# A change to a kernel

A Trainium2 kernel in Tile for eight cores. Each change is traced through the code before it is run; then its result is given, and at the end why.

## The inputs

From the reference program:

~~~python
D_MODEL = 1024
BATCH = 1
SEQ = 512
DEPTH = 1
CHUNK = 64
Q_BLOCK = 128
EPS = 1e-6
FOX_HEADS = 4
FOX_DIM = 128
GDN_HEADS = 4
GDN_DK = 128
GDN_DV = 128
GDN_CONV = 4
SB_HEADS = 4
SB_DIM = 128
MEM_TOKENS = 256
MEM_HEADS = 4
MEM_DIM = 128
D_FF = 2816
FFN_CONV = 3
N_BRANCH = 3
FOX_W = FOX_HEADS * FOX_DIM
GDN_KW = GDN_HEADS * GDN_DK
GDN_VW = GDN_HEADS * GDN_DV
SB_W = SB_HEADS * SB_DIM
MEM_W = MEM_HEADS * MEM_DIM
IN_SPLITS = (
    FOX_W, FOX_W, FOX_W, FOX_HEADS,
    GDN_KW, GDN_KW, GDN_VW, GDN_HEADS, GDN_HEADS, GDN_VW,
    SB_W, SB_W, SB_W,
    N_BRANCH * D_MODEL,
)
N_IN = sum(IN_SPLITS)
kernel_name = "hybrid_fox_gdn_stickbreak_encoder"
~~~

The reference program's inputs, by name, type and shape, before any split over the cores:

~~~text
x: bfloat16 [1, 512, 1024]
mem: bfloat16 [1, 256, 1024]
norm_mix: bfloat16 [1, 1024]
w_in: bfloat16 [1, 1024, 8204]
fox_fbias: bfloat16 [1, 4]
fox_qnorm: bfloat16 [1, 128]
fox_knorm: bfloat16 [1, 128]
gdn_conv: bfloat16 [1, 4, 1536]
gdn_a_log: bfloat16 [1, 4]
gdn_dt_bias: bfloat16 [1, 4]
gdn_onorm: bfloat16 [1, 128]
gate_bias: bfloat16 [1, 3072]
w_oa: bfloat16 [1, 512, 1024]
w_ob: bfloat16 [1, 512, 1024]
w_oc: bfloat16 [1, 512, 1024]
w_out: bfloat16 [1, 1024, 1024]
norm_xq: bfloat16 [1, 1024]
norm_mem: bfloat16 [1, 1024]
w_mq: bfloat16 [1, 1024, 512]
w_mkv: bfloat16 [1, 1024, 1024]
mq_norm: bfloat16 [1, 128]
mk_norm: bfloat16 [1, 128]
w_mo: bfloat16 [1, 512, 1024]
norm_ffn: bfloat16 [1, 1024]
w_up: bfloat16 [1, 1024, 5632]
ffn_conv: bfloat16 [1, 3, 5632]
ffn_conv_b: bfloat16 [1, 5632]
w_down: bfloat16 [1, 2816, 1024]
~~~

## The kernel

This version passes the check below.

~~~python
import math
from contextlib import ExitStack
import concourse.bass as bass
import concourse.tile as tile
from concourse import mybir
BF = mybir.dt.bfloat16
HF = mybir.dt.float16
F32 = mybir.dt.float32
AF = mybir.ActivationFunctionType
ALU = mybir.AluOpType
AX = mybir.AxisListType
P = 128
NEG = -1.0e30
EPS = 1e-6
G8 = [list(range(8))]
def input_shard_spec():
    return {}
def kernel(tc, ins, outs):
    nc = tc.nc
    out = outs[0]
    pid = nc.partition_id()
    hd = pid // 2
    eta = pid % 2
    hi = pid // 4
    NOSYNC = mybir.DependencyInfo(mybir.DependencyClass.NoSync, mybir.DependencyReason.DATA)
    epoch = {"load": None, "ops": []}
    def table(name):
        ld = nc.scalar.preload_act_table_set(name)
        for o in epoch["ops"]:
            tc.add_manual_dep(ld.ins, o.ins.name, NOSYNC, reason="act table order")
        if epoch["load"] is not None:
            tc.add_manual_dep(ld.ins, epoch["load"].ins.name, NOSYNC, reason="act table order")
        epoch["load"] = ld
        epoch["ops"] = []
    def act(out_, in_, func, **kw):
        i = nc.scalar.activation(out_, in_, func, **kw)
        if func in (AF.Exp, AF.Ln, AF.Silu):
            tc.add_manual_dep(i.ins, epoch["load"].ins.name, NOSYNC, reason="act table order")
            epoch["ops"].append(i)
        return i
    with tc.sbuf_pool(name="wts", bufs=1) as wp, tc.sbuf_pool(name="keep", bufs=1) as kp, \
            tc.psum_pool(name="psum", bufs=1) as pp:
        ph = ExitStack()
        w1p = ph.enter_context(tc.sbuf_pool(name="w1", bufs=1))
        sp = ph.enter_context(tc.sbuf_pool(name="one", bufs=1))
        tmpp = ph.enter_context(tc.sbuf_pool(name="tmp", bufs=1))
        g4p = ph.enter_context(tc.sbuf_pool(name="g4", bufs=10))
        cnt = [0]
        def T(shape, dt, name, tag=None):
            return sp.tile(shape, dt, name=name, tag=tag or name)
        def K(shape, dt, name):
            return kp.tile(shape, dt, name=name, tag=name)
        ptag = ["g"]
        PB = {"g": 3, "a": 2, "b": 2, "m": 1}
        TB = {"g": 8, "a": 3, "b": 3, "m": 3}
        def TMP(shape, dt, name):
            return tmpp.tile(shape, dt, name=name, tag="t" + ptag[0], bufs=TB[ptag[0]])
        def PS(shape, dt=F32, tag=None):
            cnt[0] += 1
            t = tag or ptag[0]
            return pp.tile(shape, dt, name=f"ps{cnt[0]}", tag="ps" + t, bufs=PB[t])
        def mm(o, l, r, start, stop):
            return nc.tensor.matmul(o, l, r, start=start, stop=stop)
        def fl(ap):
            return ap.rearrange("p a b -> p (a b)")
        table("natural_log_exp_and_others")
        xin = ins["x"][0]
        xt = []
        for i in range(4):
            t = TMP([P, 1024], BF, f"xt{i}")
            (nc.sync if i % 2 == 0 else nc.scalar).dma_start(out=t[:], in_=xin[i * 128:(i + 1) * 128, :])
            xt.append(t)
        rmap = {}
        def mkrows(name):
            r = T([P, P], BF, name)
            nc.vector.memset(r[:], 0.0)
            return r, [0]
        def addrows(rr, name, src, n):
            r, nx = rr
            r0 = nx[0]
            rmap[name] = (rr, r0)
            nx[0] += n
            nc.sync.dma_start(out=r[r0:r0 + n, :], in_=src)
        rN = mkrows("rowsN")
        rA = mkrows("rowsA")
        rB = mkrows("rowsB")
        rC = mkrows("rowsC")
        rM = mkrows("rowsM")
        FW = [128, 128, 96]
        addrows(rN, "norm_mix", ins["norm_mix"][0].rearrange("(k p) -> k p", p=128), 8)
        gcv = ins["gdn_conv"][0]
        w_in = ins["w_in"][0]
        qn = [0]
        late = []
        def wload(name, src, shape, eng=None, pool=None):
            t = (pool or wp).tile(shape, BF, name=name, tag=name)
            e = eng or nc.sync
            late.append(e.dma_start(out=t[:], in_=src))
            return t
        def wcols(name, off, n=128, eng=None):
            return wload(name, w_in[:, off].rearrange("(k p) c -> p k c", p=128), [P, 8, n], eng, w1p)
        S_ = nc.sync
        wvv = w1p.tile([P, 8, 268], BF, name="wvv", tag="wvv")
        S_.dma_start(out=wvv[:, :, 256:260], in_=w_in[:, 1536:1540].rearrange("(k p) c -> p k c", p=128))
        S_.dma_start(out=wvv[:, :, 260:268], in_=w_in[:, 3076:3084].rearrange("(k p) c -> p k c", p=128))
        addrows(rA, "ck", gcv[:, bass.ds(hd * 128 + 512, 128)], 4)
        wgk = wcols("wgk", bass.ds(hd * 128 + 2052, 128))
        addrows(rA, "cq", gcv[:, bass.ds(hd * 128, 128)], 4)
        addrows(rA, "cv", gcv[:, bass.ds(hd * 128 + 1024, 128)], 4)
        sc3 = T([P, 3], BF, "sc3")
        S_.dma_start(out=sc3[:, 0:1], in_=ins["fox_fbias"][0:1, bass.ds(hd, 1)].to_broadcast([P, 1]))
        S_.dma_start(out=sc3[:, 1:2], in_=ins["gdn_dt_bias"][0:1, bass.ds(hd, 1)].to_broadcast([P, 1]))
        S_.dma_start(out=sc3[:, 2:3], in_=ins["gdn_a_log"][0:1, bass.ds(hd, 1)].to_broadcast([P, 1]))
        wgq = wcols("wgq", bass.ds(hd * 128 + 1540, 128))
        wgv = wcols("wgv", bass.ds(hd * 128 + 2564, 128))
        addrows(rB, "fkn", ins["fox_knorm"][:, :], 1)
        addrows(rB, "fqn", ins["fox_qnorm"][:, :], 1)
        addrows(rB, "onorm", ins["gdn_onorm"][:, :], 1)
        wfk = wcols("wfk", bass.ds(hd * 128 + 512, 128), eng=S_)
        wfq = wcols("wfq", bass.ds(hd * 128, 128), eng=S_)
        S_.dma_start(out=wvv[:, :, 0:128], in_=w_in[:, bass.ds(hd * 128 + 1024, 128)].rearrange("(k p) c -> p k c", p=128))
        S_.dma_start(out=wvv[:, :, 128:256], in_=w_in[:, bass.ds(hd * 128 + 4620, 128)].rearrange("(k p) c -> p k c", p=128))
        wsk = wcols("wsk", bass.ds(hd * 128 + 4108, 128), eng=S_)
        wsq = wcols("wsq", bass.ds(hd * 128 + 3596, 128), eng=S_)
        addrows(rC, "mqn", ins["mq_norm"][:, :], 1)
        addrows(rC, "gb", ins["gate_bias"][0].rearrange("(b d) -> b d", b=3)[:, bass.ds(pid * 128, 128)], 3)
        addrows(rC, "norm_xq", ins["norm_xq"][0].rearrange("(k p) -> k p", p=128), 8)
        addrows(rC, "norm_ffn", ins["norm_ffn"][0].rearrange("(k p) -> k p", p=128), 8)
        addrows(rM, "norm_mem", ins["norm_mem"][0].rearrange("(k p) -> k p", p=128), 8)
        addrows(rM, "mkn", ins["mk_norm"][:, :], 1)
        memt = T([P, 1024], BF, "memt")
        S_.dma_start(out=memt[:], in_=ins["mem"][0, bass.ds(eta * 128, 128), :])
        wmkv = w1p.tile([P, 8, 256], BF, name="wmkv", tag="wmkv")
        mkv = ins["w_mkv"][0]
        S_.dma_start(out=wmkv[:, :, 0:128], in_=mkv[:, bass.ds(hd * 128, 128)].rearrange("(k p) c -> p k c", p=128))
        S_.dma_start(out=wmkv[:, :, 128:256], in_=mkv[:, bass.ds(hd * 128 + 512, 128)].rearrange("(k p) c -> p k c", p=128))
        wg = [wcols(f"wg{b}", bass.ds(pid * 128 + 5132 + b * 1024, 128), eng=S_) for b in range(3)]
        wgz = wcols("wgz", bass.ds(hd * 128 + 3084, 128))
        fcr = K([8, 352], BF, "fcr")
        for half in range(2):
            S_.dma_start(out=fcr[3 * half:3 * half + 3, :], in_=ins["ffn_conv"][0][:, bass.ds(pid * 352 + half * 2816, 352)])
            S_.dma_start(out=fcr[6 + half:7 + half, :], in_=ins["ffn_conv_b"][:, bass.ds(pid * 352 + half * 2816, 352)])
        wob = [wload(n, ins[n][0].rearrange("(k p) c -> p k c", p=128), [P, 4, 1024], S_) for n in ("w_oa", "w_oc", "w_ob")]
        wob = [wob[0], wob[2], wob[1]]
        wout = wp.tile([P, 8, 1024], BF, name="wout", tag="wout")
        for h in range(2):
            late.append(S_.dma_start(out=wout[:, :, h * 512:(h + 1) * 512], in_=ins["w_out"][0, :, h * 512:(h + 1) * 512].rearrange("(k p) c -> p k c", p=128)))
        early = late[-1:]
        xm = K([64, 1024], BF, "xm")
        for e in range(2):
            S_.dma_start(out=xm[e * 32:(e + 1) * 32, :], in_=xin[bass.ds(pid * 64 + e, 32, step=2), :])
        wmq = wload("wmq", ins["w_mq"][0].rearrange("(k p) c -> p k c", p=128), [P, 8, 512], S_)
        early.append(late[-1])
        ptag[0] = "g"
        idh = K([P, P], HF, "idh")
        idb = K([P, P], BF, "idb")
        onesb = K([P, P], BF, "onesb")
        ones32 = K([P, P], F32, "ones32")
        onesh = T([P, P], HF, "onesh")
        nonesh = T([P, P], HF, "nonesh")
        nc.vector.memset(onesh[:], 1.0)
        nc.vector.memset(onesb[:], 1.0)
        nc.vector.memset(ones32[:], 1.0)
        nc.vector.memset(nonesh[:], -1.0)
        epsc = K([P, 1], F32, "epsc")
        nc.vector.memset(epsc[:], EPS)
        lnsc = K([P, 1], F32, "lnsc")
        nc.vector.memset(lnsc[:], -0.5 * math.log(128.0))
        mhalf = T([P, 8], F32, "mhalf")
        nc.vector.memset(mhalf[:], -0.5)
        zo = T([P, 2], F32, "zo")
        nc.vector.memset(zo[:, 0:1], 0.0)
        nc.vector.memset(zo[:, 1:2], 1.0)
        ysend = T([P, 2, 8, 32], HF, "ysend")
        ys1 = T([P, 8, 64], HF, "ys1")
        zb = T([P, 512], BF, "zb")
        nc.vector.memset(zb[:], 0.0)
        def asel(o, i, pat, base, cm, op, fill):
            nc.gpsimd.affine_select(out=o, in_=i, pattern=pat, compare_op=op, fill=fill, base=base, channel_multiplier=cm)
        asel(idh[:], onesh[:], [[-1, P]], 0, 1, ALU.is_equal, 0.0)
        nc.vector.tensor_copy(idb[:], idh[:])
        colt = {}
        def mkcols(nm, rr, tg):
            n = rr[1][0]
            cps = PS([P, n], BF, tg)
            nc.tensor.transpose(cps[:], rr[0][0:n, :], idb[0:n, 0:n])
            ct = K([P, n], F32, nm)
            nc.vector.tensor_copy(ct[:], cps[:])
            colt[id(rr)] = ct
        mkcols("colsN", rN, "g")
        fcc = K([P, 3, 8], F32, "fcc")
        def col(name, j=0, n=1):
            rr, r0 = rmap[name]
            return colt[id(rr)][:, r0 + j:r0 + j + n]
        def exchange(dst, src, stream, pat, repeat=False):
            with tc.collective(replica_groups=G8, shared_outs=[dst], sems=1, stream=stream) as cc:
                (recv,) = cc.sems
                if repeat:
                    cc.remote_dma_broadcast_einops(dst, src, remote_sem=recv, repeat=pat)
                else:
                    cc.remote_dma_broadcast_einops(dst, src, remote_sem=recv, rearrange=pat)
                cc.wait_inc(recv, 16, acquire=[dst])
        ssx = T([P, 5], F32, "ssx")
        rx = T([P, 5], F32, "rx")
        hTp = T([P, 8, 516], HF, "hT")
        nc.vector.memset(hTp[:, :, 0:4], 0.0)
        hT = hTp[:, :, 4:516]
        junk = T([P, 1024], BF, "junk")
        junk2 = T([P, 1024], BF, "junk2")
        def rowrms(src, idx):
            if idx in (1, 3):
                nc.vector.scalar_tensor_tensor(junk2[:], src, 1.0, src, op0=ALU.mult, op1=ALU.mult, accum_out=ssx[:, idx:idx + 1])
            else:
                act(junk[:], src, AF.Square, accum_out=ssx[:, idx:idx + 1])
            nc.vector.tensor_scalar(rx[:, idx:idx + 1], ssx[:, idx:idx + 1], 1.0 / 1024, EPS, op0=ALU.mult, op1=ALU.add)
            return nc.gpsimd.tensor_tensor(rx[:, idx:idx + 1], rx[:, idx:idx + 1], mhalf[:, 0:1], op=ALU.pow)
        for i in range(4):
            lastpow = rowrms(xt[i][:], i)
            xn = TMP([P, 1024], HF, f"xn{i}")
            nc.vector.tensor_scalar(xn[:], xt[i][:], rx[:, i:i + 1], None, op0=ALU.mult)
            tp = PS([P, 8, 128], HF)
            for k in range(8):
                nc.tensor.transpose(tp[:, k, :], xn[:, k * 128:(k + 1) * 128], idh[:])
            for k in range(3):
                nc.scalar.activation(hT[:, k, i * 128:(i + 1) * 128], tp[:, k, :], AF.Copy, scale=col("norm_mix", k))
            nc.vector.tensor_tensor(hT[:, 3:8, i * 128:(i + 1) * 128], tp[:, 3:8, :], col("norm_mix", 3, 5).unsqueeze(2).to_broadcast([P, 5, 128]), op=ALU.mult)
        def proj(w, my=False, half=None):
            n = 512 if half is None else 256 + half
            n = 256 if my else n
            ps = PS([P, n])
            for k in range(8):
                if my:
                    rhs = hTp[:, k, bass.ds(eta + 4, 256, step=2)]
                elif half is not None:
                    rhs = hTp[:, k, bass.ds(eta * 256 + (4 - half), n)]
                else:
                    rhs = hT[:, k, :]
                mm(ps[:], w[:, k, 0:128], rhs, k == 0, k == 7)
            return ps
        wps = PS([P, 512], F32, "m")
        for i in range(16):
            mm(wps[:], zb[:, 0:128], zb[:], True, True)
        mkcols("colsA", rA, "g")
        with tc.issue_after(lastpow.ins):
            nc.gpsimd.memset(ys1[:], 0.0)
            U32 = T([P, P], F32, "U32")
            asel(U32[:], ones32[:], [[1, P]], 0, -1, ALU.is_ge, 0.0)
            U16 = T([P, P], HF, "U16")
            asel(U16[:], onesh[:], [[1, P]], 0, -1, ALU.is_ge, 0.0)
            gmask = T([P, P], BF, "gmask")
            asel(gmask[:], zb[:, 0:P], [[1, P]], 0, -1, ALU.is_ge, NEG)
            sbmask = T([P, P], BF, "sbmask")
            asel(sbmask[:], zb[:, 0:P], [[1, P]], 0, -1, ALU.is_gt, NEG)
            ntri = T([P, P], HF, "ntri")
            asel(ntri[:], nonesh[:], [[-1, P]], 0, 1, ALU.is_gt, 0.0)
            fmask = T([P, 512], BF, "fmask")
            for e in range(2):
                asel(fmask[:, e * 256:(e + 1) * 256], zb[:, 0:256], [[-1, 256]], e, 2, ALU.is_ge, NEG)
            m16 = T([P, P], HF, "m16")
            moff = T([P, P], HF, "moff")
            asel(moff[:].rearrange("p (a b) -> p a b", a=8), onesh[:].rearrange("p (a b) -> p a b", a=8), [[16, 8], [0, 16]], 0, -1, ALU.is_gt, 0.0)
            asel(m16[:], onesh[:], [[1, P]], 0, -1, ALU.is_gt, 0.0)
            nc.gpsimd.tensor_tensor(m16[:], m16[:], moff[:], op=ALU.subtract)
        diag = {}
        for nm in ("ck", "cq", "cv"):
            d = T([P, 4, P], BF, f"dg{nm}")
            with tc.issue_after(lastpow.ins):
                nc.gpsimd.tensor_tensor(d[:], idb[:].unsqueeze(1).to_broadcast([P, 4, P]), col(nm, 0, 4).unsqueeze(2).to_broadcast([P, 4, P]), op=ALU.mult)
            for j in range(4):
                diag[nm, j] = d[:, j, :]
        def silu_(dst, ps, n, eng=None):
            c = TMP([P, n], HF, "slc")
            nc.vector.tensor_scalar(c[:], ps, -60.0, None, op0=ALU.max)
            e = TMP([P, n], F32, "sle")
            act(e[:], c[:], AF.Exp, scale=-1.0)
            act(e[:], e[:], AF.Ln, bias=1.0)
            sg = TMP([P, n], HF, "slg")
            act(sg[:], e[:], AF.Exp, scale=-1.0)
            (eng or nc.vector).tensor_tensor(dst, c[:], sg[:], op=ALU.mult)
        def gconv(w, nm):
            ps = proj(w, half=3)
            pad = T([P, 259], HF, "p" + nm)
            nc.vector.tensor_copy(pad[:], ps[:])
            p2 = PS([P, 256])
            for j in range(4):
                mm(p2[:], diag[nm, j], pad[:, j:j + 256], j == 0, j == 3)
            r = T([P, 256], HF, "c" + nm)
            silu_(r[:], p2[:], 256, nc.gpsimd if nm == "cv" else None)
            return r
        vtok = T([P, 4, 256], HF, "vtok")
        smalls = T([P, 4, 12], F32, "smalls")
        sps_ = PS([P, 4, 12])
        for b in range(4):
            for k in range(8):
                mm(sps_[:, b, :], hT[:, k, b * 128:(b + 1) * 128], wvv[:, k, 256:268], k == 0, k == 7)
        nc.vector.tensor_copy(smalls[:], sps_[:])
        def chan_rstd(src, n, name, scale, bias2, dt=F32):
            sq = TMP([P, n], BF, name + "_sq")
            nc.scalar.activation(sq[:], src, AF.Square)
            ss = PS([P, n])
            mm(ss[:], onesb[:], sq[:], True, True)
            r = TMP([P, n], F32, name + "_ln")
            act(r[:], ss[:], AF.Ln, scale=scale, bias=epsc[:])
            r2 = TMP([P, n], dt, name + "_rs")
            act(r2[:], r[:], AF.Exp, scale=-0.5, bias=(0.0 if bias2 is None else bias2))
            return r2
        ckT = gconv(wgk, "ck")
        scf = T([P, 3], F32, "scf")
        nc.vector.tensor_copy(scf[:], sc3[:])
        ea = T([P, 1], F32, "ea")
        act(ea[:], scf[:, 2:3], AF.Exp)
        sm = T([P, 4, 3], F32, "sm")
        nc.vector.tensor_copy(sm[:], smalls[:, :, bass.ds(hd, 3, step=4)])
        y = T([P, 3, 4], F32, "y")
        nc.vector.tensor_scalar(y[:, 0, :], sm[:, :, 0], scf[:, 0:1], -1.0, op0=ALU.add, op1=ALU.mult)
        nc.vector.tensor_scalar(y[:, 1, :], sm[:, :, 1], -1.0, None, op0=ALU.mult)
        nc.vector.tensor_scalar(y[:, 2, :], sm[:, :, 2], scf[:, 1:2], None, op0=ALU.add)
        yab = T([P, 12], F32, "yab")
        yf = fl(y[:])
        nc.scalar.activation(yab[:], yf, AF.Abs)
        act(yab[:], yab[:], AF.Exp, scale=-1.0)
        act(yab[:], yab[:], AF.Ln, bias=1.0)
        spv = T([P, 3, 4], F32, "spv")
        nc.vector.scalar_tensor_tensor(fl(spv[:]), yf, 0.0, yab[:], op0=ALU.max, op1=ALU.add)
        beta = T([P, 2], F32, "beta")
        act(beta[:], spv[:, 1, bass.ds(eta * 2, 2)], AF.Exp, scale=-1.0)
        g = T([P, 2], F32, "g")
        nc.vector.tensor_scalar(g[:], spv[:, 2, bass.ds(eta * 2, 2)], ea[:], -1.0, op0=ALU.mult, op1=ALU.mult)
        tot = T([P, 4], F32, "tot")
        nc.vector.memset(tot[:, 0:1], 0.0)
        for n in range(1, 4):
            nc.vector.tensor_tensor(tot[:, n:n + 1], tot[:, n - 1:n], spv[:, 0, n - 1:n], op=ALU.add)
        Uf = T([P, 4, 128], F32, "Uf")
        for n in range(4):
            nc.gpsimd.tensor_scalar(Uf[:, n, :], U32[:], spv[:, 0, n:n + 1], tot[:, n:n + 1], op0=ALU.mult, op1=ALU.add)
        ghl = T([P, 2, 2], F32, "ghl")
        gh16 = T([P, 2], HF, "gh16")
        nc.vector.tensor_copy(gh16[:], g[:])
        nc.vector.tensor_copy(ghl[:, 0, :], gh16[:])
        nc.vector.tensor_tensor(ghl[:, 1, :], g[:], ghl[:, 0, :], op=ALU.subtract)
        Ug = TMP([P, 2, 2, 128], HF, "Ug")
        for n in range(2):
            for i in range(2):
                nc.vector.tensor_scalar(Ug[:, i, n, :], U16[:], ghl[:, i, n:n + 1], None, op0=ALU.mult)
        gps = PS([P, 4])
        mm(gps[:, 0:2], U32[:], g[:], True, True)
        mm(gps[:, 2:4], ones32[:], g[:], True, True)
        gc = T([P, 4], F32, "gc")
        nc.vector.tensor_copy(gc[:], gps[:])
        ngc = T([P, 2], F32, "ngc")
        nc.vector.tensor_scalar(ngc[:], gc[:, 0:2], -1.0, None, op0=ALU.mult)
        egc = T([P, 4], F32, "egc")
        act(egc[:], gc[:], AF.Exp)
        egl = egc[:, 2:4]
        etl = T([P, 2], F32, "etl")
        nc.vector.tensor_tensor(etl[:], gc[:, 2:4], gc[:, 0:2], op=ALU.subtract)
        act(etl[:], etl[:], AF.Exp)
        rk = chan_rstd(ckT[:], 256, "rk", 1.0, None, HF)
        kT = T([P, 2, 128], HF, "kT")
        nc.vector.tensor_tensor(fl(kT[:]), ckT[:], rk[:], op=ALU.mult)
        rps = PS([P, 2, 128])
        for n in range(2):
            for i in range(2):
                mm(rps[:, n, :], onesh[:], Ug[:, i, n, :], i == 0, False)
            mm(rps[:, n, :], idb[:], gmask[:], False, True)
        decT = T([P, 2, 128], HF, "decT")
        for n in range(2):
            act(decT[:, n, :], rps[:, n, :], AF.Exp, bias=ngc[:, n:n + 1])
        eps_ = PS([P, 256])
        for i in range(2):
            mm(eps_[:], onesh[:], fl(Ug[:, i, :, :]), i == 0, i == 1)
        expg = T([P, 256], F32, "expg")
        act(expg[:], eps_[:], AF.Exp)
        ptag[0] = "a"
        cqT = gconv(wgq, "cq")
        ptag[0] = "g"
        rq = chan_rstd(cqT[:], 256, "rq", 1.0, lnsc[:], HF)
        qT = T([P, 256], HF, "qT")
        nc.gpsimd.tensor_tensor(qT[:], cqT[:], rq[:], op=ALU.mult)
        qg = T([P, 256], HF, "qg")
        nc.gpsimd.tensor_tensor(qg[:], qT[:], expg[:], op=ALU.mult)
        kk = PS([P, 2, 128])
        for n in range(2):
            mm(kk[:, n, :], kT[:, n, :], kT[:, n, :], True, True)
        AT = T([P, 2, 128], HF, "AT")
        for n in range(2):
            nc.vector.scalar_tensor_tensor(AT[:, n, :], kk[:, n, :], beta[:, n:n + 1], decT[:, n, :], op0=ALU.mult, op1=ALU.mult)
        def bc(t):
            return t[:].unsqueeze(1).to_broadcast([P, 2, 128])
        def G4(name):
            return g4p.tile([P, 2, 128], HF, name=name, tag="g")
        AT16, NT = G4("AT16"), G4("NT")
        nc.vector.tensor_tensor(AT16[:], AT[:], bc(m16), op=ALU.mult)
        nc.vector.tensor_tensor(NT[:], AT[:], bc(moff), op=ALU.mult)
        evc = [0]
        def evac(dst, src):
            evc[0] += 1
            if evc[0] % 2:
                nc.scalar.activation(dst, src, AF.Copy)
            else:
                nc.vector.tensor_copy(dst, src)
        def evac2(d, ps):
            nc.scalar.activation(d[:, 0:1, :], ps[:, 0:1, :], AF.Copy)
            nc.vector.tensor_copy(d[:, 1:2, :], ps[:, 1:2, :])
        def tr4(src, name):
            ps = PS([P, 2, 128], HF)
            for n in range(2):
                nc.tensor.transpose(ps[:, n, :], src[:, n, :], idh[:])
            d = G4(name)
            evac2(d, ps)
            return d
        A16 = tr4(AT16, "A16")
        N_ = tr4(NT, "N_")
        def mm4(l, r, name, add=None):
            ps = PS([P, 2, 128])
            for n in range(2):
                mm(ps[:, n, :], l[:, n, :], r[:, n, :], True, add is None)
                if add is not None:
                    mm(ps[:, n, :], idh[:], add[:, n, :], False, True)
            d = G4(name)
            evac2(d, ps)
            return d
        ptag[0] = "b"
        cvT = gconv(wgv, "cv")
        mkcols("colsB", rB, "m")
        mkcols("colsC", rC, "m")
        ptag[0] = "m"
        ktp = PS([P, 2, 128], HF)
        for n in range(2):
            nc.tensor.transpose(ktp[:, n, :], kT[:, n, :], idh[:])
        vke = T([P, 2, 256], HF, "vke")
        kt = T([P, 2, 128], HF, "kt")
        for n in range(2):
            nc.vector.tensor_scalar(vke[:, n, 128:256], ktp[:, n, :], egc[:, n:n + 1], None, op0=ALU.mult)
            nc.vector.tensor_scalar(kt[:, n, :], ktp[:, n, :], etl[:, n:n + 1], None, op0=ALU.mult)
        vtp = PS([P, 2, 128], HF)
        for n in range(2):
            nc.tensor.transpose(vtp[:, n, :], cvT[:, n * 128:(n + 1) * 128], idh[:])
        nc.scalar.activation(vke[:, :, 0:128], vtp[:], AF.Copy)
        ptag[0] = "g"
        V = G4("V")
        nc.gpsimd.tensor_tensor(V[:], bc(idh), AT16[:], op=ALU.subtract)
        A2 = mm4(AT16, A16, "A2")
        A2T = mm4(A16, AT16, "A2T")
        U1 = mm4(A2, V, "U1", add=V)
        A4 = mm4(A2T, A2, "A4")
        A4T = mm4(A2, A2T, "A4T")
        A8 = mm4(A4T, A4, "A8")
        U2 = mm4(A4, U1, "U2", add=U1)
        U3 = mm4(A8, U2, "U3", add=U2)
        YT = mm4(N_, U3, "YT")
        Y = mm4(U3, N_, "Y")
        V2 = G4("V2")
        nc.gpsimd.tensor_tensor(V2[:], bc(idh), YT[:], op=ALU.subtract)
        Y2 = mm4(YT, Y, "Y2")
        Y2T = mm4(Y, YT, "Y2T")
        r_ = T([P, 2, 256], HF, "r_")
        ps = PS([P, 2, 256])
        for n in range(2):
            mm(ps[:, n, :], U3[:, n, :], vke[:, n, :], True, True)
        evac2(r_, ps)
        Z1 = mm4(Y2, V2, "Z1", add=V2)
        Y4 = mm4(Y2T, Y2, "Y4")
        ZT = mm4(Y4, Z1, "ZT", add=Z1)
        aps = PS([P, 2, 128])
        for n in range(2):
            mm(aps[:, n, :], kT[:, n, :], qT[:, n * 128:(n + 1) * 128], True, True)
        atT = T([P, 2, 128], HF, "atT")
        nc.vector.tensor_tensor(atT[:], aps[:], decT[:], op=ALU.mult)
        uw = T([P, 2, 256], HF, "uw")
        ps = PS([P, 2, 256])
        for n in range(2):
            mm(ps[:, n, :], ZT[:, n, :], r_[:, n, :], True, True)
        nc.scalar.activation(uw[:, 0, :], ps[:, 0, :], AF.Copy, scale=beta[:, 0:1])
        nc.vector.tensor_scalar(uw[:, 1, :], ps[:, 1, :], beta[:, 1:2], None, op0=ALU.mult)
        s1p = PS([P, 128])
        mm(s1p[:], kt[:, 0, :], uw[:, 0, 0:128], True, True)
        S1 = T([P, P], HF, "S1")
        nc.vector.tensor_copy(S1[:], s1p[:])
        mps = PS([P, 2, 128])
        mm(mps[:, 1, :], uw[:, 1, 128:256], kt[:, 1, :], True, True)
        mm(mps[:, 0, :], kt[:, 0, :], uw[:, 0, 128:256], True, True)
        MT1 = T([P, P], HF, "MT1")
        nc.vector.scalar_tensor_tensor(MT1[:], idh[:], egl[:, 1:2], mps[:, 1, :], op0=ALU.mult, op1=ALU.subtract)
        M0 = T([P, P], HF, "M0")
        nc.vector.scalar_tensor_tensor(M0[:], idh[:], egl[:, 0:1], mps[:, 0, :], op0=ALU.mult, op1=ALU.subtract)
        s2p = PS([P, 128])
        mm(s2p[:], MT1[:], S1[:], True, False)
        mm(s2p[:], kt[:, 1, :], uw[:, 1, 0:128], False, True)
        S2 = T([P, P], HF, "S2")
        nc.vector.tensor_copy(S2[:], s2p[:])
        srv = T([P, 8, 128], HF, "srv")
        exchange(srv[:], S2[:], "s2", "R p f -> S p R f", repeat=True)
        qps = PS([P, 2, 128])
        for n in range(2):
            mm(qps[:, n, :], uw[:, n, 128:256], atT[:, n, :], True, True)
        Qt = T([P, 2, 128], HF, "Qt")
        nc.vector.tensor_tensor(fl(Qt[:]), qg[:], fl(qps[:]), op=ALU.subtract)
        q1p = PS([P, 128])
        mm(q1p[:], M0[:], Qt[:, 1, :], True, True)
        Qc = T([P, 2, 128], HF, "Qc")
        qci = nc.vector.tensor_scalar(Qc[:, 0, :], Qt[:, 0, :], zo[:, bass.ds(eta, 1)], None, op0=ALU.mult)
        for d in early:
            tc.add_manual_dep(d.ins, qci.ins.name, mybir.DependencyInfo(mybir.DependencyClass.Sync, mybir.DependencyReason.DATA), reason="load behind the state exchange")
        nc.vector.tensor_scalar(Qc[:, 1, :], q1p[:], zo[:, bass.ds(eta, 1)], None, op0=ALU.mult)
        ptag[0] = "g"
        zps = proj(wgz, half=0)
        zs = T([P, 256], HF, "zs")
        silu_(zs[:], zps[:], 256, nc.gpsimd)
        ptag[0] = "g"
        gsend = T([P, 8, 3, 64], HF, "gsend")
        def gate(b):
            ps = proj(wg[b])
            e1 = TMP([P, 512], F32, f"ge{b}")
            nc.vector.tensor_scalar(e1[:], ps[:], col("gb", b), -60.0, op0=ALU.add, op1=ALU.max)
            act(e1[:], e1[:], AF.Exp, scale=-1.0)
            act(e1[:], e1[:], AF.Ln, bias=1.0)
            act(gsend[:, :, b, :].rearrange("p s (e i) -> p s i e", e=2), e1[:].rearrange("p (s i e) -> p s i e", s=8, e=2), AF.Exp, scale=-1.0)
        gate(1)
        ops_ = PS([P, 256])
        mm(ops_[:], zb[:, 0:128], zb[:, 0:256], True, False)
        for n in range(2):
            mm(ops_[:, n * 128:(n + 1) * 128], uw[:, n, 0:128], atT[:, n, :], False, False)
        mm(ops_[:, 128:256], S1[:], Qt[:, 1, :], False, False)
        opsl = mm(ops_[:], srv[:, bass.ds(hd * 2, 1), :], fl(Qc[:]), False, True)
        ro = chan_rstd(ops_[:], 256, "ro", 1.0 / 128, None)
        og = T([P, 256], HF, "og")
        nc.vector.scalar_tensor_tensor(og[:], ops_[:], col("onorm"), ro[:], op0=ALU.mult, op1=ALU.mult)
        ptag[0] = "m"
        mkcols("colsM", rM, "m")
        rowrms(memt[:], 4)
        mn = TMP([P, 1024], HF, "mn")
        nc.vector.tensor_scalar(mn[:], memt[:], rx[:, 4:5], None, op0=ALU.mult)
        tp = PS([P, 8, 128], HF)
        for k in range(8):
            nc.tensor.transpose(tp[:, k, :], mn[:, k * 128:(k + 1) * 128], idh[:])
        mT = TMP([P, 8, 128], HF, "mT")
        nc.vector.tensor_tensor(mT[:], tp[:], col("norm_mem", 0, 8).unsqueeze(2).to_broadcast([P, 8, 128]), op=ALU.mult)
        ps = PS([P, 256])
        for k in range(8):
            mm(ps[:], mT[:, k, :], wmkv[:, k, :], k == 0, k == 7)
        mst = T([P, 2], F32, "mst")
        mk = T([P, 128], HF, "mk")
        act(mn[:, 0:128], ps[:, 0:128], AF.Square, accum_out=mst[:, 0:1])
        act(mst[:, 1:2], mst[:, 0:1], AF.Ln, scale=1.0 / 128, bias=epsc[:])
        act(mst[:, 1:2], mst[:, 1:2], AF.Exp, scale=-0.5)
        nc.vector.tensor_scalar(mk[:], ps[:, 0:128], mst[:, 1:2], None, op0=ALU.mult)
        kvs = T([P, 2, 128], HF, "kvs")
        nc.vector.tensor_copy(kvs[:, 1, :], ps[:, 128:256])
        tp = PS([P, 128], HF)
        nc.tensor.transpose(tp[:], mk[:], idh[:])
        nc.vector.tensor_scalar(kvs[:, 0, :], tp[:], col("mkn"), None, op0=ALU.mult)
        ptag[0] = "a"
        fkp = proj(wfk)
        rfk = chan_rstd(fkp[:], 512, "rfk", 1.0 / 128, None)
        fkT = T([P, 512], HF, "fkT")
        nc.vector.scalar_tensor_tensor(fkT[:], fkp[:], col("fkn"), rfk[:], op0=ALU.mult, op1=ALU.mult)
        for b2 in range(2):
            ps = PS([P, 2, 256])
            for b in range(2):
                bb = b2 * 2 + b
                for k in range(8):
                    mm(ps[:, b, :], hT[:, k, bb * 128:(bb + 1) * 128], wvv[:, k, 0:256], k == 0, k == 7)
            nc.scalar.activation(vtok[:, 2 * b2:2 * b2 + 2, :], ps[:], AF.Copy)
        fqp = proj(wfq, my=True)
        rfq = chan_rstd(fqp[:], 256, "rfq", 1.0 / 128, lnsc[:])
        fqT = T([P, 256], HF, "fqT")
        nc.vector.scalar_tensor_tensor(fqT[:], fqp[:], col("fqn"), rfq[:], op0=ALU.mult, op1=ALU.mult)
        pts = []
        for qt in range(2):
            W = 256 * (qt + 1)
            ps = PS([P, W])
            qk = mm(ps[:], fqT[:, qt * 128:(qt + 1) * 128], fkT[:, 0:W], True, False)
            if qt:
                tc.add_manual_dep(qk.ins, opsl.ins.name, NOSYNC, reason="order")
            mm(ps[:], ones32[:], Uf[:, 0:2 * (qt + 1), :], False, False)
            mm(ps[:, 256 * qt:256 * qt + 256], idb[:], fmask[:, bass.ds(eta * 256, 256)], False, True)
            nm = T([P, 1], F32, f"fnm{qt}")
            nc.vector.tensor_reduce(nm[:], ps[:], axis=AX.X, op=ALU.max, negate=True)
            pe = T([P, W], HF, f"fpe{qt}")
            su = T([P, 1], F32, f"fsu{qt}")
            act(pe[:], ps[:], AF.Exp, bias=nm[:], accum_out=su[:])
            rs = T([P, 1], F32, f"frs{qt}")
            nc.vector.reciprocal(rs[:], su[:])
            nc.vector.tensor_scalar(pe[:], pe[:], rs[:], None, op0=ALU.mult)
            tp = PS([P, W // 128, 128], HF)
            for kb in range(W // 128):
                nc.tensor.transpose(tp[:, kb, :], pe[:, kb * 128:(kb + 1) * 128], idh[:])
            pt = T([P, W // 128, 128], HF, f"fpt{qt}")
            evac(pt[:], tp[:])
            pts.append(pt)
        fyp = PS([P, 256])
        for qt in range(2):
            W = 256 * (qt + 1)
            pt = pts[qt]
            for kb in range(W // 128):
                mm(fyp[:, qt * 128:(qt + 1) * 128], vtok[:, kb, 0:128], pt[:, kb, :], kb == 0, kb == W // 128 - 1)
        evac(ysend[:, 0, :, :].rearrange("p a b -> p (a b)"), fyp[:])
        ptag[0] = "b"
        skp = proj(wsk)
        skT = T([P, 512], HF, "skT")
        nc.scalar.activation(skT[:], skp[:], AF.Copy)
        sqp = proj(wsq, my=True)
        sqT = T([P, 256], HF, "sqT")
        nc.scalar.activation(sqT[:], sqp[:], AF.Copy, scale=128.0 ** -0.5)
        place = {0: (0, 0), 3: (0, 256), 1: (1, 0), 2: (1, 192)}
        wid = {0: 256, 1: 192, 2: 128, 3: 64}
        lz = T([P, 2, 320], F32, "lz")
        spn = T([P, 2, 320], HF, "spn")
        for b in range(2):
            ps = PS([P, 320])
            for kb in ((0, 3), (1, 2))[b]:
                o = place[kb][1]
                w = wid[kb]
                mm(ps[:, o:o + w], skT[:, kb * 128:(kb + 1) * 128], sqT[:, 64 * kb:256], True, False)
                mm(ps[:, o:o + 64], idb[:], sbmask[:, bass.ds(eta, 64, step=2)], False, True)
            e1 = TMP([P, 320], F32, f"sbe{b}")
            nc.scalar.activation(e1[:], ps[:], AF.Abs)
            act(e1[:], e1[:], AF.Exp, scale=-1.0)
            act(e1[:], e1[:], AF.Ln, bias=1.0)
            nc.vector.scalar_tensor_tensor(spn[:, b, :], ps[:], 0.0, e1[:], op0=ALU.max, op1=ALU.add)
            nc.vector.scalar_tensor_tensor(lz[:, b, :], ps[:], 0.0, e1[:], op0=ALU.min, op1=ALU.subtract)
        aT = T([P, 2, 320], HF, "aT")
        for b in range(2):
            ps = PS([P, 320])
            for kb in ((0, 3), (1, 2))[b]:
                o = place[kb][1]
                w = wid[kb]
                mm(ps[:, o:o + w], ntri[:], spn[:, b, o:o + w], True, kb == 3)
                for k2 in range(kb + 1, 4):
                    b2, o2 = place[k2]
                    mm(ps[:, o + 64 * (k2 - kb):o + w], nonesh[:], spn[:, b2, o2:o2 + wid[k2]], False, k2 == 3)
            nc.vector.tensor_tensor(lz[:, b, :], lz[:, b, :], ps[:], op=ALU.add)
            act(aT[:, b, :], lz[:, b, :], AF.Exp)
        syp = PS([P, 256])
        for kb in range(4):
            b, o = place[kb]
            mm(syp[:, 64 * kb:256], vtok[:, kb, 128:256], aT[:, b, o:o + wid[kb]], kb == 0, kb == 3)
        evac(ysend[:, 1, :, :].rearrange("p a b -> p (a b)"), syp[:])
        ptag[0] = "m"
        for b in (0, 2):
            ptag[0] = "m"
            gate(b)
        nc.vector.tensor_tensor(ys1[:, bass.ds(eta * 4, 4), :].rearrange("p a b -> p (a b)"), og[:], zs[:], op=ALU.mult)
        xps = PS([P, 8, 64], BF)
        for k in range(8):
            nc.tensor.transpose(xps[:, k, :], xm[:, k * 128:(k + 1) * 128], idb[0:64, 0:64])
        xT = K([P, 8, 64], BF, "xT")
        nc.vector.tensor_copy(xT[:], xps[:])
        kvr = K([P, 8, 256], HF, "kvr")
        exchange(kvr[:], fl(kvs[:]), "kv", "R p f -> S p R f", repeat=True)
        grv = K([P, 8, 192], HF, "grv")
        exchange(grv[:], gsend[:].rearrange("p s b t -> p s (b t)"), "g", "R p S f -> S p R f")
        yrv = []
        for b in (0, 2, 1):
            t = K([P, 8, 64 if b == 1 else 32], HF, f"yrv{b}")
            exchange(t[:], ys1[:] if b == 1 else ysend[:, b // 2, :, :], f"y{b}", "R p S f -> S p R f")
            yrv.append((b, t))
        ph.close()
        ph = ExitStack()
        sp = ph.enter_context(tc.sbuf_pool(name="two", bufs=1, reuse_waits="tile"))
        tmpp = ph.enter_context(tc.sbuf_pool(name="tmp2", bufs=1, reuse_waits="tile"))
        TB["g"] = 10
        ptag[0] = "g"
        gated = []
        for b, yr in yrv:
            ps = PS([P, 8, 64])
            for m in range(8):
                for h in range(4):
                    w_ = wob[b][:, h, m * 128:(m + 1) * 128]
                    if b == 1:
                        mm(ps[:, m, :].rearrange("p (e i) -> p e i", e=2), w_,
                           yr[:, bass.ds(hi + 2 * h, 1), :].rearrange("p o (i e) -> p (o e) i", e=2), h == 0, h == 3)
                    else:
                        mm(ps[:, m, :], w_, yr[:, 2 * h:2 * h + 2, :], h == 0, h == 3)
            t = T([P, 8, 64], HF, f"gt{b}")
            gt_last = nc.vector.tensor_tensor(t[:], ps[:], grv[:, :, b * 64:(b + 1) * 64], op=ALU.mult)
            gated.append(t)
        for j in range(3):
            cps = PS([P, 8], BF, "b")
            nc.tensor.transpose(cps[0:FW[j], :], fcr[:, j * 128:j * 128 + FW[j]], idb[0:8, 0:8])
            nc.vector.tensor_copy(fcc[0:FW[j], j, :], cps[0:FW[j], :])
        late.clear()
        wmo = wload("wmo", ins["w_mo"][0].rearrange("(k p) c -> p k c", p=128), [P, 4, 1024], S_)
        wup = ins["w_up"][0]
        wua = wload("wua", wup[:, bass.ds(pid * 352, 352)].rearrange("(k p) c -> p k c", p=128), [P, 8, 352], S_, sp)
        wub = wload("wub", wup[:, bass.ds(pid * 352 + 2816, 352)].rearrange("(k p) c -> p k c", p=128), [P, 8, 352], S_, sp)
        wdn = sp.tile([P, 3, 1024], BF, name="wdn", tag="wdn")
        for j in range(3):
            late.append(S_.dma_start(out=wdn[0:FW[j], j, :], in_=ins["w_down"][0, bass.ds(pid * 352 + j * 128, FW[j]), :]))
        for d in late:
            tc.add_manual_dep(d.ins, gt_last.ins.name, mybir.DependencyInfo(mybir.DependencyClass.Sync, mybir.DependencyReason.DATA), reason="load behind the exchanges")
        mix = T([P, 8, 64], HF, "mix")
        nc.vector.tensor_tensor(mix[:], gated[0][:], gated[1][:], op=ALU.add)
        nc.vector.tensor_tensor(mix[:], mix[:], gated[2][:], op=ALU.add)
        def warm(src, n, tag="b"):
            w_ = PS([P, 512], F32, tag)
            for _ in range(n):
                mm(w_[:, 0:src.free_size()], idb[:], src, True, True)
        def linear(w, src, nk):
            r = []
            for c in range(2):
                ps = PS([P, 4, 64], F32, "ga"[c])
                for m in range(4):
                    for k in range(nk):
                        mm(ps[:, m, :], w[:, k, (4 * c + m) * 128:(4 * c + m + 1) * 128], src(k), k == 0, k == nk - 1)
                r.append(ps)
            return r
        warm(fl(gated[0][:]), 3)
        gbc = [col(n_, 0, 8).unsqueeze(2).to_broadcast([P, 8, 64]) for n_ in ("norm_xq", "norm_ffn")]
        x1 = T([P, 8, 64], F32, "x1")
        xg = T([P, 8, 64], HF, "xg")
        sq1 = T([P, 8, 64], BF, "sq1")
        for c, ps in enumerate(linear(wout, lambda k: mix[:, k, :], 8)):
            h = slice(4 * c, 4 * c + 4)
            nc.vector.tensor_tensor(x1[:, h, :], ps[:], xT[:, h, :], op=ALU.add)
            xgi = nc.vector.tensor_tensor(xg[:, h, :], x1[:, h, :], gbc[0][:, h, :], op=ALU.mult)
            nc.scalar.activation(sq1[:, h, :], x1[:, h, :], AF.Square)
        dgf = T([P, 6, 96], HF, "dgf")
        with tc.issue_after(xgi.ins):
            for half in range(2):
                for d in range(3):
                    nc.vector.tensor_scalar(dgf[0:96, 3 * half + d, :], idh[0:96, 0:96], fcc[0:96, 2, 3 * half + d:3 * half + d + 1], None, op0=ALU.mult)
        qps = PS([P, 4, 64])
        for h in range(4):
            for k in range(8):
                if True:
                    mm(qps[:, h, :], wmq[:, k, h * 128:(h + 1) * 128], xg[:, k, :], k == 0, k == 7)
        ss = PS([P, 64], F32, "m")
        for m in range(8):
            mm(ss[:], onesb[:], sq1[:, m, :], m == 0, m == 7)
        te = T([P, 64], F32, "te")
        nc.vector.tensor_scalar(te[:], ss[:], EPS / 1024, EPS * EPS, op0=ALU.mult, op1=ALU.add)
        sq2 = T([P, 256], BF, "sq2")
        nc.scalar.activation(sq2[:], fl(qps[:]), AF.Square)
        ss2 = PS([P, 4, 64], F32, "a")
        mm(ss2[:], ones32[:], te[:].unsqueeze(1).to_broadcast([P, 4, 64]), True, False)
        mm(fl(ss2[:]), onesb[:], sq2[:], False, True)
        warm(sq2[:], 8)
        rl = T([P, 256], F32, "rl")
        act(rl[:], fl(ss2[:]), AF.Ln, scale=1.0 / 128)
        rmq = T([P, 256], F32, "rmq")
        act(rmq[:], rl[:], AF.Exp, scale=-0.5, bias=lnsc[:])
        mqT = T([P, 4, 64], HF, "mqT")
        nc.vector.scalar_tensor_tensor(fl(mqT[:]), fl(qps[:]), col("mqn"), rmq[:], op0=ALU.mult, op1=ALU.mult)
        sps = PS([P, 2, 256])
        for h in range(4):
            po = (h % 2) * 64
            for e in range(2):
                mm(sps[po:po + 64, h // 2, e * 128:(e + 1) * 128], mqT[:, h, :], kvr[:, 2 * h + e, 0:128], True, True)
        warm(fl(mqT[:]), 8)
        mnm = T([P, 2], F32, "mnm")
        nc.vector.tensor_reduce(mnm[:], sps[:], axis=AX.X, op=ALU.max, negate=True)
        mp = T([P, 2, 256], HF, "mp")
        msu = T([P, 2], F32, "msu")
        for j in range(2):
            act(mp[:, j, :], sps[:, j, :], AF.Exp, bias=mnm[:, j:j + 1], accum_out=msu[:, j:j + 1])
        mrs = T([P, 2], F32, "mrs")
        nc.vector.reciprocal(mrs[:], msu[:])
        for j in range(2):
            nc.vector.tensor_scalar(mp[:, j, :], mp[:, j, :], mrs[:, j:j + 1], None, op0=ALU.mult)
        tp = PS([P, 2, 2, 128], HF)
        for j in range(2):
            for e in range(2):
                nc.tensor.transpose(tp[:, j, e, :], mp[:, j, e * 128:(e + 1) * 128], idh[:])
        mpt = T([P, 2, 2, 128], HF, "mpt")
        nc.vector.tensor_copy(mpt[:], tp[:])
        mop = PS([P, 4, 64])
        for h in range(4):
            for e in range(2):
                mm(mop[:, h, :], kvr[:, 2 * h + e, 128:256], mpt[:, h // 2, e, (h % 2) * 64:(h % 2) * 64 + 64], e == 0, e == 1)
        mo = T([P, 4, 64], HF, "mo")
        nc.vector.tensor_copy(mo[:], mop[:])
        x2 = T([P, 8, 64], F32, "x2")
        sq3 = T([P, 8, 64], BF, "sq3")
        xg3 = T([P, 8, 64], F32, "xg3")
        for c, ps in enumerate(linear(wmo, lambda k: mo[:, k, :], 4)):
            h = slice(4 * c, 4 * c + 4)
            nc.vector.tensor_tensor(x2[:, h, :], ps[:], x1[:, h, :], op=ALU.add)
            nc.scalar.activation(sq3[:, h, :], x2[:, h, :], AF.Square)
            nc.vector.tensor_tensor(xg3[:, h, :], x2[:, h, :], gbc[1][:, h, :], op=ALU.mult)
        ss = PS([P, 64], F32, "m")
        for m in range(8):
            mm(ss[:], onesb[:], sq3[:, m, :], m == 0, m == 7)
        x2h = T([P, 8, 64], HF, "x2h")
        nc.vector.tensor_copy(x2h[:].rearrange("p m (i e) -> p m e i", e=2), x2[:].rearrange("p m (e i) -> p m e i", e=2))
        warm(fl(sq3[:]), 6)
        r3 = T([P, 64], F32, "r3")
        act(r3[:], ss[:], AF.Ln, scale=1.0 / 1024, bias=epsc[:])
        act(r3[:], r3[:], AF.Exp, scale=-0.5)
        h3a = []
        for c in range(2):
            h = slice(4 * c, 4 * c + 4)
            h3 = T([P, 4, 64], HF, f"h3{c}")
            h3i = nc.vector.tensor_tensor(
                h3[:].rearrange("p m (i e) -> p m e i", e=2),
                xg3[:, h, :].rearrange("p m (e i) -> p m e i", e=2),
                r3[:].rearrange("p (e i) -> p e i", e=2).unsqueeze(1).to_broadcast([P, 4, 2, 32]), op=ALU.mult)
            ha = T([P, 8, 256], HF, f"h3a{c}")
            exchange(ha[:], fl(h3[:]), f"h3{c}", "R p f -> S p R f", repeat=True)
            h3a.append(ha[:].rearrange("p r (m t) -> p r m t", m=4))
        x2t = T([64, 1024], HF, "x2t")
        for c in range(2):
            ps = PS([64, 512], F32, "b")
            for m in range(4):
                mm(ps[:, m * 128:(m + 1) * 128], x2h[:, 4 * c + m, :], idh[:], True, True)
            with tc.issue_after(h3i.ins):
                nc.vector.tensor_copy(x2t[:, c * 512:(c + 1) * 512], ps[:])
        x2a = T([64, 8, 1024], HF, "x2a")
        exchange(x2a[:], x2t[:], "x2", "R p f -> S p R f", repeat=True)
        table("silu_and_others")
        sel = T([64, 192], HF, "sel")
        nc.vector.memset(sel[:], 0.0)
        nc.vector.tensor_copy(sel[:, 64:128], idh[0:64, 0:64])
        NQ = 4
        DQ = 1024 // NQ
        x2v = x2a[:].rearrange("p r (q c f) -> p r q c f", q=NQ, c=2)
        tt_ = T([P, 3, 512], BF, "tt_")
        ups = {}
        for lo, hi, jhs in ((0, 4, (0, 1)), (4, 8, (0, 1)), (0, 8, (2, 3, 4, 5))):
            for jh in jhs:
                j, half = jh // 2, jh % 2
                if lo == 0:
                    ups[jh] = PS([P, 512], F32, "gggmgg"[jh])
                for k in range(lo, hi):
                    mm(ups[jh][0:FW[j], :], (wua, wub)[half][:, k, j * 128:j * 128 + FW[j]], h3a[k // 4][:, :, k % 4, :], k == 0, k == 7)
        ET = mybir.EngineType
        with tc.manual_schedule(engines={ET.Activation, ET.DVE}):
            for j in range(2):
                w = FW[j]
                cs = [TMP([P, 512], F32, f"cu{half}{j}") for half in range(2)]
                sa = TMP([P, 512], F32, f"sa{j}")
                for half in range(2):
                    ps, cu = ups[2 * j + half], cs[half]
                    nc.scalar.activation(cu[0:w, :], ps[0:w, :], AF.Identity, scale=fcc[0:w, j, 3 * half + 2:3 * half + 3], bias=fcc[0:w, j, 6 + half:7 + half])
                    if half == 1:
                        act(sa[0:w, :], cs[0][0:w, :], AF.Silu)
                    for d in (1, 2):
                        nc.vector.scalar_tensor_tensor(cu[0:w, d:512], ps[0:w, 0:512 - d], fcc[0:w, j, 3 * half + 2 - d:3 * half + 3 - d],
                                                       cu[0:w, d:512], op0=ALU.mult, op1=ALU.add)
                nc.vector.tensor_tensor(tt_[0:w, j, :], sa[0:w, :], cs[1][0:w, :], op=ALU.mult)
            sa = TMP([P, 512], F32, "sa2")
            cps_ = []
            for half in range(2):
                ps = ups[4 + half]
                up = T([P, 514], HF, f"up{half}")
                nc.gpsimd.memset(up[0:96, 0:2], 0.0)
                nc.scalar.activation(up[0:96, 2:258], ps[0:96, 0:256], AF.Copy)
                if half == 0:
                    nc.scalar.activation(up[0:96, 258:514], ps[0:96, 256:512], AF.Copy)
                else:
                    nc.vector.tensor_copy(up[0:96, 258:514], ps[0:96, 256:512])
                cp = PS([P, 512], F32, "m" if half else "g")
                for d in range(3):
                    mm(cp[0:96, :], dgf[0:96, 3 * half + d, :], up[0:96, d:d + 512], d == 0, d == 2)
                if half == 0:
                    act(sa[0:96, :], cp[0:96, :], AF.Silu, bias=fcc[0:96, 2, 6:7])
                cps_.append(cp)
            for lo, hi in ((0, 256), (256, 512)):
                nc.vector.scalar_tensor_tensor(tt_[0:96, 2, lo:hi], cps_[1][0:96, lo:hi], fcc[0:96, 2, 7:8], sa[0:96, lo:hi], op0=ALU.add, op1=ALU.mult)
            wps_ = {}
            for hf in range(2):
                for b in range(4):
                    wps_[hf, b] = PS([P, 512], F32, ("aabb", "gggm")[hf][b])
                    for j in range(3):
                        mm(wps_[hf, b][:], tt_[0:FW[j], j, b * 128:(b + 1) * 128], wdn[0:FW[j], j, hf * 512:(hf + 1) * 512], j == 0, j == 2)
            pds = []
            for q in range(NQ):
                pd = T([P, 4, DQ], BF, f"pd{q}")
                for b in range(4):
                    evac(pd[:, b, :], wps_[q // 2, b][:, (q % 2) * DQ:(q % 2 + 1) * DQ])
                pds.append(pd)
        for q in range(NQ):
            pd = pds[q]
            prv = T([P, 8, DQ // 2], BF, f"prv{q}")
            exchange(prv[:], pd[:].rearrange("p b (c f) -> p (b c) f", c=2), f"pd{q}", "R p S f -> S p R f")
            fps = PS([P, DQ // 2], F32, "abab"[q])
            for e in range(2):
                mm(fps[:], sel[:, 64 - 64 * e:192 - 64 * e], x2v[:, bass.ds(hd * 2 + e, 1), q, bass.ds(eta, 1), :], e == 0, False)
            for R in range(8):
                mm(fps[:], idb[:], prv[:, R, :], False, R == 7)
            fin = T([P, DQ // 2], BF, f"fin{q}")
            nc.vector.tensor_copy(fin[:], fps[:])
            fall = T([P, 8, DQ // 2], BF, f"fall{q}")
            exchange(fall[:], fin[:], f"fin{q}", "R p f -> S p R f", repeat=True)
            (nc.sync, nc.scalar)[q % 2].dma_start(
                out=out[0, :, q * DQ:(q + 1) * DQ].rearrange("(b p) (c f) -> p b c f", p=128, f=DQ // 2),
                in_=fall[:].rearrange("p (b c) f -> p b c f", c=2))
        warm(tt_[:, 0, :], 8, "g")
        ph.close()
~~~

## The check

Each version is built for the chip and then run in the instruction-level simulator with its race detector on. The run must end, and the outputs must be finite and agree with the reference within bounds. A version can fail by a data race, a semaphore race, a deadlock, NaN or inf, wrong values, a read of memory that it has not written, or a refusal by the build. The simulator fills memory that was never written with NaN and refuses most reads of bytes that still belong to an earlier tile. Tile gives a tile its slot at its first write; tiles of one tag take their slots in the order in which the code first writes them, while other ready work may be reordered; a deadlock over slots is found when the kernel is built. The race detector takes semaphore waits and drains, with what follows from them, as order. Queue order serves between TensorE's matmuls and transposes, except in the row-tile case below; on another engine it does not order a compute instruction's write after an earlier compute instruction's read, whatever the distance. It also counts as data races, when nothing orders them, two engines on one PSUM bank and 32-partition quadrant, reads included; two matmuls from different row tiles of one tiling mode into one bank and quadrant; and two Pool instructions in which different Q7 cores both read or both write the same 16 partitions, the cores being counted from each operand's start partition. A wait on an engine's compute instruction covers its earlier compute instructions. Most reads of SBUF or PSUM bytes last written under another tensor's name are refused, padding included.

## Change 1, to the kernel above

~~~diff
--- before.py
+++ after.py
@@ -178,7 +178,7 @@
         def asel(o, i, pat, base, cm, op, fill):
             nc.gpsimd.affine_select(out=o, in_=i, pattern=pat, compare_op=op, fill=fill, base=base, channel_multiplier=cm)
         asel(idh[:], onesh[:], [[-1, P]], 0, 1, ALU.is_equal, 0.0)
-        nc.vector.tensor_copy(idb[:], idh[:])
+        nc.gpsimd.tensor_copy(idb[:], idh[:])
         colt = {}
         def mkcols(nm, rr, tg):
             n = rr[1][0]
@@ -209,11 +209,10 @@
         junk2 = T([P, 1024], BF, "junk2")
         def rowrms(src, idx):
             if idx in (1, 3):
-                nc.vector.scalar_tensor_tensor(junk2[:], src, 1.0, src, op0=ALU.mult, op1=ALU.mult, accum_out=ssx[:, idx:idx + 1])
+                nc.vector.scalar_tensor_tensor(junk2[:], src, 1.0 / 1024, src, op0=ALU.mult, op1=ALU.mult, accum_out=ssx[:, idx:idx + 1])
             else:
-                act(junk[:], src, AF.Square, accum_out=ssx[:, idx:idx + 1])
-            nc.vector.tensor_scalar(rx[:, idx:idx + 1], ssx[:, idx:idx + 1], 1.0 / 1024, EPS, op0=ALU.mult, op1=ALU.add)
-            return nc.gpsimd.tensor_tensor(rx[:, idx:idx + 1], rx[:, idx:idx + 1], mhalf[:, 0:1], op=ALU.pow)
+                act(junk[:], src, AF.Square, scale=1.0 / 32, accum_out=ssx[:, idx:idx + 1])
+            return nc.gpsimd.tensor_scalar(rx[:, idx:idx + 1], ssx[:, idx:idx + 1], EPS, -0.5, op0=ALU.add, op1=ALU.pow)
         for i in range(4):
             lastpow = rowrms(xt[i][:], i)
             xn = TMP([P, 1024], HF, f"xn{i}")
@@ -224,6 +223,7 @@
             for k in range(3):
                 nc.scalar.activation(hT[:, k, i * 128:(i + 1) * 128], tp[:, k, :], AF.Copy, scale=col("norm_mix", k))
             nc.vector.tensor_tensor(hT[:, 3:8, i * 128:(i + 1) * 128], tp[:, 3:8, :], col("norm_mix", 3, 5).unsqueeze(2).to_broadcast([P, 5, 128]), op=ALU.mult)
+        first = [None]
         def proj(w, my=False, half=None):
             n = 512 if half is None else 256 + half
             n = 256 if my else n
@@ -235,7 +235,9 @@
                     rhs = hTp[:, k, bass.ds(eta * 256 + (4 - half), n)]
                 else:
                     rhs = hT[:, k, :]
-                mm(ps[:], w[:, k, 0:128], rhs, k == 0, k == 7)
+                i = mm(ps[:], w[:, k, 0:128], rhs, k == 0, k == 7)
+                if k == 0:
+                    first[0] = i
             return ps
         wps = PS([P, 512], F32, "m")
         for i in range(16):
@@ -511,11 +513,13 @@
         gsend = T([P, 8, 3, 64], HF, "gsend")
         def gate(b):
             ps = proj(wg[b])
+            gm = first[0]
             e1 = TMP([P, 512], F32, f"ge{b}")
             nc.vector.tensor_scalar(e1[:], ps[:], col("gb", b), -60.0, op0=ALU.add, op1=ALU.max)
             act(e1[:], e1[:], AF.Exp, scale=-1.0)
             act(e1[:], e1[:], AF.Ln, bias=1.0)
             act(gsend[:, :, b, :].rearrange("p s (e i) -> p s i e", e=2), e1[:].rearrange("p (s i e) -> p s i e", s=8, e=2), AF.Exp, scale=-1.0)
+            return gm
         gate(1)
         ops_ = PS([P, 256])
         mm(ops_[:], zb[:, 0:128], zb[:, 0:256], True, False)
@@ -640,7 +644,9 @@
         ptag[0] = "m"
         for b in (0, 2):
             ptag[0] = "m"
-            gate(b)
+            gm = gate(b)
+            if b:
+                tc.add_manual_dep(gm.ins, opsl.ins.name, NOSYNC, reason="order")
         nc.vector.tensor_tensor(ys1[:, bass.ds(eta * 4, 4), :].rearrange("p a b -> p (a b)"), og[:], zs[:], op=ALU.mult)
         xps = PS([P, 8, 64], BF)
         for k in range(8):
~~~

### Trace

1. The hunks, in order.
 - H1: the copy `idb <- idh` moves from VectorE to GpSimd. Both are `[128,128]` SBUF tiles, HF to BF.
 - H2: in `rowrms` the 1/1024 moves into the square (`1.0 / 1024` on VectorE, `scale=1.0 / 32` on ScalarE). The VectorE `tensor_scalar` and the GpSimd `tensor_tensor` pow become one GpSimd `tensor_scalar` from `ssx` to `rx`. `mhalf` loses its only reader.
 - H3: a Python list `first = [None]` is added.
 - H4: `proj` stores its k==0 matmul in `first[0]`.
 - H5: `gate` captures that matmul and returns it.
 - H6: for b=2 a NoSync edge is added between `gm` and `opsl`. No tile shape, pool or tag changes.

2. H1, legality and order. The writer is `asel(idh[:], onesh[:], ...)` on GpSimd, and the new reader is `nc.gpsimd.tensor_copy(idb[:], idh[:])`. Both operands are SBUF, so the rule that GpSimd has no PSUM path is not touched.
 - Can the copy read `idh` before it is written? The Trainium skill's GPSIMD page warns that consecutive Pool instructions are not a barrier between Q7 cores.
 - Here both instructions start at partition 0 and cover 128 partitions, so core k writes 16k..16k+15 and reads the same 16. The read-after-write is on a named tile, so Tile records it and supplies the wait. No core reads or writes another core's partitions.

3. H1, readers of `idb`. The first is `nc.tensor.transpose(cps[:], rr[0][0:n, :], idb[0:n, 0:n])` with n=8 for `rN`.
 - It follows the copy in the code, and TensorE's dependency now points at Pool instead of VectorE.
 - Later Pool readers, the three `d` products of `diag`, read `idb` from partition 0 as well.
 - The values 0 and 1 are exact in HF and in BF. The bytes are written under the name `idb` before any read.

4. H1, cycle check. The copy needs only `idh`, which needs `onesh`, a VectorE memset. Nothing on that path waits on `colsN` or on the power instructions. The blocks `tc.issue_after(lastpow.ins)` do not contain the copy, so it is not forced behind `lastpow`.

5. H2, arithmetic on VectorE (idx 1, 3). `scalar_tensor_tensor(junk2, src, 1.0 / 1024, src, mult, mult, accum_out=...)` gives (x/1024)·x per element, and the sum over 1024 columns is the mean square. 1/1024 is a power of two, so the scaling adds no rounding. `ssx` is F32. The BF output `junk2` is never read.

6. H2, arithmetic on ScalarE (idx 0, 2, 4). The ScalarE page gives `func(scale * in + bias)`, so Square with scale 1/32 gives x²/1024. The accumulator output adds the fp32 results along the free dim. All five columns of `ssx` therefore hold the mean square.
 - Is any column still handled as a raw sum? `ssx` is read only at the new `tensor_scalar`, which adds `EPS` without a 1/1024. The scale is applied exactly once in both branches.
 - `rowrms(memt[:], 4)` takes the ScalarE branch, since 4 is not in (1, 3), and is consistent too.

7. H2, the power. `nc.gpsimd.tensor_scalar(rx, ssx, EPS, -0.5, op0=ALU.add, op1=ALU.pow)` gives (mean + 1e-6)^-0.5. The old chain gave (sum/1024 + EPS)^-0.5 with `mhalf` as the exponent, the same value up to rounding. The base is at least 1e-6, so no NaN or inf can arise.
 - Is the operand form legal? Both tensors are F32 SBUF `[128,1]` with immediate scalars. The kernel has a GpSimd `tensor_scalar` with two ops in `Uf`, and `ALU.pow` on GpSimd in the removed line. The combination of immediate exponent and `tensor_scalar` is new. The Trainium skill does not say whether this combination is accepted, so a small doubt remains; nothing printed speaks against it.

8. H2, ordering of `ssx` and `rx`. The writers of `ssx` are ScalarE (columns 0, 2, 4) and VectorE (1, 3), one 4-byte column per call. The reader is now Pool instead of VectorE.
 - First trip, i=0: ScalarE writes `ssx[:,0:1]`, Pool reads it and writes `rx[:,0:1]`, and VectorE reads `rx[:, 0:1]` for `xn0`. Each crossing is a dependency on a named tile, so it is waited on.
 - Middle trip, i=1: the VectorE accumulator output feeds Pool. The accumulator write belongs to the tracked `accum_out` operand.
 - Last trip, i=3: the same, and `lastpow` is the returned instruction.
 - Call idx 4 repeats the pattern. The columns are disjoint, so a late write of column 1 cannot meet the Pool read of column 0.
 - Removing the VectorE step takes a write of `rx` away. The Pool instruction is now the sole writer of each column, before its first read. In-place reading of `rx` is gone as well.

9. H2, `lastpow` and `mhalf`. `lastpow.ins` is still a Pool instruction, so `issue_after` still attaches the Pool instructions in its blocks. `mhalf` is written by a memset and never read, and no unwritten read results. Its slot in pool `one` stays, so space does not grow. `Square` is not among the functions that `act` ties to the table epoch, so the table order is unaffected.

10. H3 to H5, Python values. `proj` is called from `gconv`, for `wgz`, and for the attention inputs; each call overwrites `first[0]` at k=0. In `gate`, `gm = first[0]` follows `ps = proj(wg[b])` immediately, so it is that gate's own first matmul. The name `i` inside `proj` is local and harms no outer loop. `gate(1)` discards the result.

11. H6, direction. In `tc.add_manual_dep(ld.ins, o.ins.name, ...)` the table load comes behind the earlier ops, so the first argument is the one that waits. Hence `gm` of gate 2 is held behind `opsl`. `opsl` is the `ops_` matmul that reads `srv`, traced after `gate(1)` and before `gate(2)`, so the edge points backward. For b=0 `if b:` skips it.

12. H6, can this close a cycle? `opsl` needs `srv` (exchange `s2`), `Qc`, and the earlier matmuls into `ops_`. None needs a result of gate 2. What waits on gate 2 is `gsend`, hence exchange `g`, hence `grv`; `s2` comes before all of these.
 - Slots: gate 2's PSUM is tag `psm`, one buffer. Order there: `colsM`, the `memt` transposes, the `wmkv` product, the `mk` transpose, gate 0, gate 2, `xps`. While gate 2 waits, `xps` waits behind it, and `opsl` needs neither.
 - `ops_` is in tag `psg`, and no later tile precedes it there. The temporaries `ge0` and `ge2` use tag `tm` with three buffers, after `mn` and `mT`; none lies on the path to `opsl`.
 - Across the cores, each `s2` send takes its data from `S2`, which needs no gate 2, so no core's `opsl` waits for another's gate 2.

13. H6, data safety. The edge removes no wait. A NoSync edge between two TensorE instructions fixes their order only, and no data passes between them: gate 2 writes `psm`, while `opsl` writes a `psg` tile, which is another bank. Program order among matmuls is enough, as the PSUM page has their writes land in issue order.

14. Weighing. The values agree (steps 5 to 7), every changed access has a tracked producer (2, 3, 8), and the new edge points backward with no slot loop (12). The riskiest new access is the Pool `tensor_scalar` reading `ssx` from two engines; it closes on the tracked column of `accum_out`. The remaining doubt is the build's view of `pow` as a second op with an immediate on GpSimd. The forecast is a pass.

Verdict before the run: it passes the check (chance of passing: 91 in 100).

### Result

The version was refused by the build.

~~~text
AssertionError: tensor_scalar on nc.gpsimd: op0=add and op1=pow must each be one of bypass, add, subtract, mult, max, min, is_equal, is_gt, is_ge, is_le, is_lt, the Pool engine's TENSOR_SCALAR op set (neuron-cc: NCC_IXCG966 "Instruction engine check failed (Pool)"; a bit-vector op pair is a Vector-engine-only form there, NCC_IBIR766). not_equal and the bit-vector ops run on nc.vector.tensor_scalar; divide, pow, mod and abs_max on neither engine's tensor_scalar
~~~

## Trying a fix

The message refuses a `tensor_scalar` on `nc.gpsimd` with op0=add and op1=pow: pow is outside the Pool engine's op set for it, and it adds that neither engine's `tensor_scalar` takes pow. Change 1 set this off in `rowrms`, where one such instruction replaced a VectorE `tensor_scalar` and a GpSimd `tensor_tensor` pow. The only other Pool `tensor_scalar`, in `Uf`, uses mult and add, both listed. The repair can compute (mean + EPS)^-0.5 with pow in a `tensor_tensor`, the form of the passing kernel, with `mhalf` as exponent. EPS must still be added once. A Pool `tensor_tensor` add of `epsc`, the F32 `[P, 1]` tile filled with EPS, does that; the 1/1024 stays in the squares and the VectorE step stays gone.

~~~diff
--- before.py
+++ after.py
@@ -213,5 +213,6 @@
             else:
                 act(junk[:], src, AF.Square, scale=1.0 / 32, accum_out=ssx[:, idx:idx + 1])
-            return nc.gpsimd.tensor_scalar(rx[:, idx:idx + 1], ssx[:, idx:idx + 1], EPS, -0.5, op0=ALU.add, op1=ALU.pow)
+            nc.gpsimd.tensor_tensor(rx[:, idx:idx + 1], ssx[:, idx:idx + 1], epsc[:], op=ALU.add)
+            return nc.gpsimd.tensor_tensor(rx[:, idx:idx + 1], rx[:, idx:idx + 1], mhalf[:, 0:1], op=ALU.pow)
         for i in range(4):
             lastpow = rowrms(xt[i][:], i)
~~~

No Pool `tensor_scalar` carries pow any more, and the pow line is the one that passed before. The new add reads `ssx` and `epsc`, both written earlier, and all operands start at partition 0, so each Q7 core keeps its own 16 partitions. Tile tracks `rx` between the two instructions, and no tile is added. What the refusal may have hidden is the `opsl` edge on gate 2 and the `idb` copy; both trace clean, so a pass is likely. Chance of passing: 91 in 100.

The patched version passed the check.

The run confirms that the add and the pow as two Pool `tensor_tensor` instructions cure the fault; the patched version was not run on a chip. It gives up the single-instruction form, and `mhalf` has its reader again. The VectorE step between square and power stays gone. The scaling, the `idb` copy and the `opsl` edge passed together with it, none tested alone. The code shows no other place to mend.

## Why change 1 failed

The rule comes from the build's message: on GpSimd each op of a `tensor_scalar` has to be in that instruction's own set, whatever another Pool instruction accepts. The build stops on an assertion; the first such call in the code is `rowrms(xt[i][:], i)` at i=0, and no wait or slot enters it. Before the change the line was protected because its power ran through `tensor_tensor`, with the exponent as a tensor.

On a chip. The build refuses this version, so no program exists and nothing reaches a chip.

The trace in hindsight. Step 7 went wrong. It asked "Is the operand form legal?" and answered from two precedents: `Uf`, and `ALU.pow` on GpSimd in the removed `tensor_tensor`. Each shows half; neither shows pow inside `tensor_scalar`. The step did call the combination new, then closed with "nothing printed speaks against it", which takes the lack of a printed rule for permission. Step 14 ranked the `ssx` read as the riskiest access but named this doubt as the one remaining, and the verdict gave 91.

The printed hint was the passing code's shape: mult and add ran in VectorE's `tensor_scalar`, and a second instruction and a constant tile, `mhalf`, served the power alone. That suggests the limit without stating it; the exact op list comes from the message.

Steps 5 and 6, on the scaling, agree with the patched version, which keeps those lines. Its run showed no second fault behind the refusal.

To carry over. When a change folds an ALU op into a different instruction, check that op against that instruction's own op set on its engine: pow accepted in `tensor_tensor` says nothing of pow in `tensor_scalar`, which by the message takes it on neither GpSimd nor VectorE.
